# A change to a kernel

A Trainium2 kernel in raw Bass. Each change is traced through the code before it is run; then its result is given, and at the end why.

## The inputs

From the reference program:

~~~python
D_MODEL = 1024
BATCH = 1
SEQ = 256
DEPTH = 2
N_A_LAYERS = DEPTH // 2
N_B_LAYERS = DEPTH - N_A_LAYERS
D_FF = 2816
FFN_HALF = 0.5
EPS = 1e-6
MEM_TOKENS = 256
MEM_HEADS = 4
MEM_HEAD_DIM = 64
MEM_WIDTH = MEM_HEADS * MEM_HEAD_DIM
MIX_WIDTH = D_MODEL - MEM_WIDTH
CONV_CH = MIX_WIDTH
CONV_WIDTH = 3
MLA_HEADS = 6
QK_NOPE_DIM = 128
QK_ROPE_DIM = 64
QK_HEAD_DIM = QK_NOPE_DIM + QK_ROPE_DIM
V_HEAD_DIM = 128
Q_LORA_RANK = 384
KV_LORA_RANK = 256
ROPE_THETA = 10000.0
Q_BLOCK = 128
MEM_LEN = 256
D_RG = 1024
RG_BLOCKS = 4
RG_BLOCK = D_RG // RG_BLOCKS
RG_C = 8.0
CONV_W = 4
D_ML = 1024
ML_HEADS = 4
ML_HEAD_DIM = D_ML // ML_HEADS
ML_CHUNK = 128
D_XA = 1024
XA_HEADS = 4
XA_HEAD_DIM = D_XA // XA_HEADS
N_BRANCH = 3
N_IN = 2 * D_RG + 2 * D_ML + 2 * ML_HEADS + D_XA + N_BRANCH * D_MODEL
D_FF_2 = 3584
N_EXPERTS = 8
TOP_K = 2
MOE_BLOCK = 128
N_DENSE = (DEPTH + 1) // 2
N_MOE = DEPTH // 2
_drawn_inputs = setup_inputs
def setup_inputs(seed=0):
    out = dict(first_inputs(seed))
    for name, value in second_inputs(seed + 1).items():
        if name != "x":
            out[name + "_2"] = value
    return out
def setup_inputs(seed=0):
    import zlib
    import numpy as np
    out = dict(_drawn_inputs(seed))
    spreads = {}
    factors = {'mem_norm_g': 8.0,
     'g_mem_q': 8.0,
     'g_mem_k': 8.0,
     'g_q_lora': 8.0,
     'g_q_nope': 8.0,
     'g_q_rope': 8.0,
     'kv_norm_g': 6.234,
     'g_ckv': 7.4,
     'g_k_nope': 8.0,
     'g_k_rope': 8.0,
     'conv_rg_b_2': 182.032,
     'rg_b_a_2': 200.0,
     'rg_b_x_2': 200.0,
     'conv_ml_b_2': 11.475,
     'ml_b_i_2': 64.0,
     'ml_norm_g_2': 23.34,
     'mem_norm_g_2': 8.0,
     'b_merge_2': 3.699,
     'router_b_2': 39.36,
     'conv_rg_w_2': 22.352,
     'rg_w_a_2': 64.0,
     'rg_w_x_2': 64.0,
     'rg_lambda_2': 64.0,
     'norm_ffn_g_2': 8.0,
     'w_br_rg_2': 8.0}
    for name, (base, spread) in spreads.items():
        noise = np.random.default_rng([zlib.crc32(name.encode()), seed]).standard_normal(out[name].shape)
        drawn = base * np.exp(spread * noise) if base else spread * noise
        out[name] = jnp.asarray(drawn.astype(out[name].dtype))
    for name, factor in factors.items():
        out[name] = (out[name] * factor).astype(out[name].dtype)
    return out
~~~

## The kernel

This version passes the check below. Parts that the changes do not touch are left out, as marked.

~~~python
from contextlib import ExitStack
import numpy as np
import concourse.bass as bass
from concourse import mybir
F32 = mybir.dt.float32
F32R = mybir.dt.float32r
I32 = mybir.dt.int32
ACT = mybir.ActivationFunctionType
ALU = mybir.AluOpType
AXX = mybir.AxisListType.X
PARTS = 128
TOK = 256
TT = TOK // PARTS
D = 1024
KT = D // PARTS
# ... lines 16 to 19 left out
CT = CONV_CH // PARTS
MLA_HEADS, NOPE, ROPE, VHD = 6, 128, 64, 128
# ... lines 22 to 27 left out
CHUNK = 512
NCHUNK = D_FF2 // CHUNK
UNIT = 16 * PARTS
BODY = 6
RING = 3
# ... lines 33 to 54 left out
        at += n
    return plan, start, at
PLAN, START, DENSE_UNITS = unit_plan()
# ... lines 58 to 68 stand in the diff
    out = []
    for name, n in PLAN:
        if name == "conv_in":
            out += [(name, 0, 1), ("memkv0", 0, 2), (name, 1, n - 1)]
        elif name == "mla_in":
            out += [("dkv", 0, 1), ("kr", 0, 1), (name, 0, 3), ("memkv1", 0, 2), ("uk", 0, 1), ("kv0", 0, 1), ("uv", 0, 1),
                    ("kv0", 1, 1), ("uq", 0, 1), ("kv0", 2, 1), ("uq", 1, 1), ("kv0", 3, 2)]
        elif name[:2] == "kv":
# ... lines 77 to 81 left out
AT = {name: [] for name, n in PLAN}
# ... lines 83 to 88 left out
ORDERED = len(STREAM)
SPLIT = [is_parted(name) for name in UNIT_OF]
RANK = [sum(SPLIT[:u]) for u in range(ORDERED + 1)]
# ... lines 92 to 95 left out
ROTATES = [rotates(name) for name in UNIT_OF]
SLOT = [sum(ROTATES[:u]) for u in range(ORDERED + 1)]
# ... lines 98 to 106 left out
EXPERT_UNITS = 6 * NCHUNK
def param_plan():
    cols = [("norm_g", 6 * KT), ("mem_norm_g", 2 * KT), ("g_mem_q", 2), ("g_mem_k", 2), ("conv_w", 3 * CT),
# ... lines 110 to 122 left out
def const_plan():
    cols = [("ident", PARTS), ("ones", 256), ("blocks", PARTS), ("rot", PARTS), ("before", PARTS),
# ... lines 125 to 164 left out
    def add(self, name, n):
        self[name] = self.get(name, 0) + n
        return self[name]
    def now(self, name):
        return self.get(name, 0)
def two_blocks(nc, stream, experts, params, consts, positions, x_in, mem1, mem2, out):
    mem2_in = mem2
    ctx = ExitStack()
    with ctx:
        def sb(name, shape, dt=F32):
            return ctx.enter_context(nc.sbuf_tensor(name, shape, dt))
        def sem(name):
            return ctx.enter_context(nc.semaphore(name))
        ring = sb("ring", [PARTS, RING, UNIT])
        half_hi = sb("half_hi", [PARTS, HALVES, HALF], F32R)
        half_lo = sb("half_lo", [PARTS, HALVES, HALF], F32R)
        h_hi = sb("h_hi", [PARTS, KT, TOK], F32R)
# ... lines 182 to 192 stand in the diff
        con = sb("con", [PARTS, CONST_COLS])
        rs = sb("rs", [PARTS, 6 * TOK])
        sg = sb("sg", [PARTS, 2, 512])
        hid = sb("hid", [PARTS, 2, 512])
        at_s, at_p = hid[:, 0, :], hid[:, 1, :]
        at_t = sb("at_t", [PARTS, 512])
        small = sb("small", [PARTS, 6])
        gate_w = sb("gate_w", [PARTS, 2 * KT, 32 + HEADS])
# ... lines 201 to 208 left out
        bank = [ctx.enter_context(nc.psum_tensor(f"bank{i}", [PARTS, 512], F32)) for i in range(8)]
        def page(i, tiles=KT, width=TOK):
# ... lines 211 to 223 left out
        unit_full = [sem(f"unit_full{i}") for i in range(RING)]
        unit_done = sem("unit_done")
# ... lines 226 to 229 left out
        lo_ready = sem("lo_ready")
# ... lines 231 to 237 left out
        expert_full = [sem(f"expert_full{i}") for i in range(BODY - RING)]
# ... lines 239 to 250 left out
        mem_loaded = sem("mem_loaded")
# ... lines 252 to 256 left out
        normed = sem("normed")
# ... lines 258 to 270 left out
        y_ready = sem("y_ready")
        mix_in = sem("mix_in")
        rope_done = sem("rope_done")
        rope_read = sem("rope_read")
# ... lines 275 to 314 left out
        sc_out = sem("sc_out")
        moe_x = sem("moe_x")
# ... lines 317 to 322 stand in the diff
        def wait(eng, s, value):
            if type(value) is int and value <= 0:
# ... lines 325 to 329 left out
            def did(self, ins):
                ins.then_inc(self.s, 1)
                self.n = self.n + 1
            def wait(self):
                wait(self.eng, self.s, self.n)
        def wait_read(eng, p):
            eng.wait_ge(bank_read[p % 3], p // 3 + 1)
# ... lines 337 to 353 left out
        def two(b):
            return b[:, :].rearrange("p (m t) -> p m t", m=2)
        def tokens(i, width):
            return page_of[i][:, 0:TT * width].rearrange("p (m c) -> p m c", m=TT)
        EU0 = ORDERED
# ... lines 359 to 369 left out
        sin_t, cos_t = angle[:, 1, :], angle[:, 2, :]
        c_kv, c_q, q_nope = page(7)[:, 0:2, :], page(7)[:, 2:5, :], page(9, MLA_HEADS)
        q_rope, q_rot = page(3)[:, 0:3, :], page(3)[:, 3:6, :]
        rs_flat, sg_flat = rs, sg[:, :, :].rearrange("p a b -> p (a b)")
# ... lines 374 to 382 stand in the diff
        ml_c, ml_q, ml_k, ml_v = page(3), page(11), page(4), tokens(5, D)
        ml_h = ml_y = ml_q
# ... lines 385 to 388 left out
        ye_hi, ye_lo = (a[:, :, :].rearrange("p a b -> p (a b)") for a in (hid_hi, hid_lo))
# ... lines 390 to 395 left out
        w_hi = [expert_parts[:, i, 0:UNIT] for i in range(RING)]
        w_lo = [expert_parts[:, RING, 0:UNIT], expert_parts[:, RING + 1, 0:UNIT],
                half_lo[:, 0:2, :].rearrange("p h c -> p (h c)")]
        @block.sync
        def _(sp):
            def first_unit(s):
                sp.dma_start(ring[:, s, :], stream[STREAM[s], :, :]).then_inc(unit_full[s], 16)
            sp.dma_start(X, x_in).then_inc(x_loaded, 16)
            sp.dma_start(par[:, 0:GAINS], params[:, 0:GAINS]).then_inc(gains_loaded, 16)
            first_unit(0)
            first_unit(1)
            sp.dma_start(con[:], consts).then_inc(loaded, 16)
            first_unit(2)
            sp.dma_start(par[:, GAINS:], params[:, GAINS:]).then_inc(loaded, 16)
            sp.dma_start(mem_raw, mem1).then_inc(mem_in, 16)
            def reload(u, r=0):
                if SPLIT[u - RING]:
                    sp.wait_ge(lo_ready, 2 * BODY * r + 2 * (RANK[u - RING] + 1))
                else:
                    sp.wait_ge(unit_done, BODY * r + (u - RING + 1))
                at = STREAM[u] if type(r) is int else bass.ds(BODY * r + STREAM[u], 1)
                sp.dma_start(ring[:, u % RING, :], stream[at, :, :]).then_inc(unit_full[u % RING], 16)
            for u0, n in stretches():
                loops = n // BODY if n >= 2 * BODY else 0
                if loops:
                    with sp.Fori(0, loops) as r:
# ... lines 422 to 425 left out
            def expert_in(s, r):
                full = unit_full[s] if s < RING else expert_full[s - RING]
                sp.dma_start(expert_ring[s], experts[s if type(r) is int else bass.ds(BODY * r + s, 1), :, :]).then_inc(full, 16)
# ... lines 429 to 439 stand in the diff
            with sp.Fori(1, EXPERTS * EXPERT_UNITS // BODY) as r:
                for s in range(BODY):
                    expert_load(s, r)
            sp.wait_ge(cnt_ready, 1)
            passes = sp.value_load(cnt[0:1, 0:1], min_val=EXPERTS, max_val=2 * EXPERTS)
            with sp.If(passes > EXPERTS):
                with sp.Fori(0, EXPERTS * EXPERT_UNITS // BODY) as r:
                    for s in range(BODY):
                        expert_load(s, r, EXPERTS * EXPERT_UNITS)
            sp.wait_ge(final_ready, 1)
            sp.dma_start(out, H).then_inc(stored, 16)
            sp.wait_ge(stored, 16)
        @block.gpsimd
        def _(pool):
            pool.dma_start(angle[:, 0, :].bitcast(I32), positions).then_inc(pos_loaded, 16)
            def low(u, r=0):
                for s in range(2):
                    h = 2 * RANK[u] + s
                    pool.wait_ge(hi_ready, 2 * BODY * r + (h + 1))
                    nc.gpsimd.tensor_tensor(half_lo[:, h % HALVES, :], ring[:, u % RING, s * HALF:(s + 1) * HALF],
                                            half_hi[:, h % HALVES, :].bitcast(F32), ALU.subtract).then_inc(lo_ready, 1)
# ... lines 461 to 475 left out
        def _(pe):
            t = Tally()
            mm = nc.tensor.matmul
            def unit(u, r=0):
                pe.wait_ge(unit_full[u % RING], 16 * (BODY // RING) * r + 16 * (u // RING + 1))
                return ring[:, u % RING, :]
            def half(u, s, r=0):
                h = 2 * RANK[u] + s
                pe.wait_ge(lo_ready, 2 * BODY * r + (h + 1))
                return half_hi[:, h % HALVES, :], half_lo[:, h % HALVES, :]
            def products(dst, w_hi, w_lo, x_hi, x_lo, start, stop, shared=False):
                mm(dst, w_hi, x_hi, start=start, stop=False, skip_group_check=shared)
                mm(dst, w_hi, x_lo, start=False, stop=False, skip_group_check=shared)
                return mm(dst, w_lo, x_hi, start=False, stop=stop, skip_group_check=shared)
            def split_columns(b, u, r=0, fresh=False):
                for m in range(2):
                    w_hi, w_lo = half(u, m, r)
                    for k in range(KT):
                        if fresh and m == 0 and k == KT // 2:
                            pe.wait_ge(h_split, 2 * t.now("split"))
                        cols = slice(k * PARTS, (k + 1) * PARTS)
# ... lines 497 to 505 stand in the diff
                            k = 4 * s + i
# ... lines 507 to 517 stand in the diff
                w_hi, w_lo = half(u, m)
                for k in range(KT):
                    cols = slice(k * PARTS, (k + 1) * PARTS)
                    last = products(b[:, m * 256:m * 256 + 256], w_hi[:, cols], w_lo[:, cols], h_hi[:, k, :],
                                    h_lo[:, k, :], k == 0, k == KT - 1)
                last.then_inc(first_done if m == 0 else unit_done, 1)
            def opening(first, second=None):
                n = t.add("entry", 1)
                parts = [first + (0,), first + (1,)] + ([second + (0,)] if second else [])
# ... lines 527 to 535 left out
                for i, (b, u, m) in enumerate(parts):
                    w_hi, w_lo = half(u, m)
                    for k in range(KT):
                        if n > 1 and i == 0 and k % 2 == 0:
                            pe.wait_ge(xg_hi, 4 * n - 4 + k // 2 + 1)
                        cols = slice(k * PARTS, (k + 1) * PARTS)
                        dst = b[:, m * 256:m * 256 + 256]
# ... lines 543 to 545 left out
                for i, (b, u, m) in enumerate(parts):
                    w_hi, w_lo = half(u, m)
# ... lines 548 to 552 left out
                    last.then_inc(first_done if m == 0 else unit_done, 1)
# ... lines 554 to 566 left out
            def project_opening(units):
                pairs = []
                for u in units[:2]:
                    p = SLOT[u]
                    wait(pe, bank_read[p % 3], p // 3)
# ... lines 572 to 584 stand in the diff
                        continue
                    w = unit(u)
                    for m in range(2):
                        for k in range(KT):
                            cols = w[:, k * 256:(k + 1) * 256]
                            if token_major:
                                last = mm(b[:, m * 256:m * 256 + 256], src[:, k, m * PARTS:(m + 1) * PARTS], cols,
                                          start=k == 0, stop=k == KT - 1)
                            else:
                                last = mm(b[:, m * 256:m * 256 + 256], cols[:, m * PARTS:(m + 1) * PARTS], src[:, k, :],
                                          start=k == 0, stop=k == KT - 1)
                    last.then_inc(unit_done, 1)
# ... lines 597 to 621 left out
            def wait_normed():
                pe.wait_ge(normed, t.now("norm"))
            def ffn(u0, nf, beside=None):
                h0 = t.now("hid")
                pair = ffn_banks(u0)
# ... lines 627 to 629 left out
                def down(i, u, r=0):
                    pe.wait_ge(hid_ready, 2 * r + (h0 + i + 1))
                    for k in range(2):
                        w_hi, w_lo = half(u, k, r)
                        for m in range(KT):
                            cols = slice(m * PARTS, (m + 1) * PARTS)
# ... lines 636 to 640 left out
                        last.then_inc(first_done if k == 0 else unit_done, 1)
# ... lines 642 to 647 left out
                wait_last_read(pe, u0, pair[1][0])
# ... lines 649 to 660 left out
            def attention(heads, pieces, value, dv_tiles, dv, between=None, after=None, first=None):
# ... lines 662 to 680 left out
                def values(h):
                    pe.wait_ge(pt_ready, t.now("head"))
                    wait(pe, y_ready, t.now("y"))
                    for j in range(dv_tiles):
                        lo = 64 * (h % 2) if dv == 64 else 0
# ... lines 686 to 819 left out
            def values(h):
                pe.wait_ge(pt_ready, t.now("head"))
                wait(pe, y_ready, t.now("y"))
# ... lines 823 to 832 left out
            pe.wait_ge(normed, mem_k_normed)
# ... lines 834 to 842 left out
            pe.wait_ge(rope_read, t.now("rope"))
# ... lines 844 to 850 left out
            pe.wait_ge(y_ready, t.now("y"))
            project(Y_mla, AT["out1"])
            ffn(AT["ffn11"][0], D_FF // 256)
            for l in range(2):
                U = {name[:-1]: AT[name] for name, n in PLAN if name[-1] == str(l) and name[:2] != "ff"}
                if l == 0:
                    project(mem2, U["kv"][5:7], token_major=True)
                    stream_norm()
# ... lines 859 to 865 stand in the diff
                    project(None, U["kv"][4:8], token_major=True, parts=mem2_parts)
                pe.wait_ge(h_split, 2 * t.add("split", 1))
# ... lines 868 to 872 left out
                project(H, U["xq"])
                pe.wait_ge(abs_ready, 2 + l)
                wait_read(pe, SLOT[U["xq"][3]])
# ... lines 876 to 880 left out
                def block_diagonal(src, u):
# ... lines 882 to 889 left out
                    last.then_inc(unit_done, 1)
                    t.add("quad", 1)
                pe.wait_ge(y_ready, t.now("y"))
# ... lines 893 to 900 left out
                last.then_inc(unit_done, 1)
# ... lines 902 to 925 left out
                def ml_sums(h, n):
# ... lines 927 to 931 left out
                    for s in range(TT):
                        mm(bank[7][:, 0:TOK], ones, at_t[:, s * TOK:(s + 1) * TOK], start=s == 0, stop=s == TT - 1)
# ... lines 934 to 937 left out
                for h in range(HEADS):
                    project(H, U["mo"][h:h + 1])
                    pe.wait_ge(w_ready, n + h)
# ... lines 941 to 963 stand in the diff
                pe.wait_ge(xg_ready, j + 1)
                for k in (2 * j, 2 * j + 1):
# ... lines 966 to 969 left out
            def turn_x(j):
                if turned_in[j] < 3:
                    wait_last_read(pe, ORDERED, turned_in[j])
                for m in range(TT):
                    for i in range(2):
# ... lines 975 to 984 stand in the diff
            pe.wait_ge(sum_ready, 1)
            for c in range(TT):
# ... lines 987 to 1013 left out
            def scatter(n):
                pe.wait_ge(ye_ready, n + 1)
                for j in range(4):
                    for m in range(2):
                        cols = slice((2 * j + m) * PARTS, (2 * j + m + 1) * PARTS)
# ... lines 1019 to 1026 left out
            with pe.Fori(0, passes) as n:
                def expert_half(u, s, c):
                    pe.wait_ge(moe_lo, 2 * EXPERT_UNITS * n + 24 * c + (2 * u + s + 1))
                    return w_hi[u % RING], w_lo[u % RING]
                def columns(u, b, c=0):
                    for k in range(KT):
                        if k % 2 == 0:
                            hi, lo = expert_half(u + k // 4, k // 2 % 2, c)
                        cols = slice((k % 4) * CHUNK, (k % 4 + 1) * CHUNK)
                        last = products(b[:, :], xs_hi[:, k, :], xs_lo[:, k, :], hi[:, cols], lo[:, cols], k == 0, k == KT - 1)
                        if k % 4 == 3:
                            last.then_inc(unit_done, 1)
# ... lines 1039 to 1044 left out
                def down(i, u, c=0):
                    pe.wait_ge(ht_ready, NCHUNK * n + 2 * c + (i + 1))
                    for k in range(4):
                        hi, lo = expert_half(u + k // 2, k % 2, c)
                        rows_k = slice(k * SLOTS, (k + 1) * SLOTS)
                        for s in range(2):
                            cols = slice((k % 2) * D + s * 512, (k % 2) * D + (s + 1) * 512)
                            last = products(bank[5 + s][:, :], hT_hi[:, i % 2, rows_k], hT_lo[:, i % 2, rows_k],
                                            hi[:, cols], lo[:, cols], i == 0 and k == 0, i == NCHUNK - 1 and k == 3)
                        if k % 2:
                            last.then_inc(unit_done, 1)
# ... lines 1056 to 1083 left out
        def _(act):
            t = Tally()
            steps = Steps(act, act_step)
            def squares(src, nk):
                nc.scalar.activation(SQ[:, 0:nk, :], src[:, 0:nk, :], ACT.Square).then_inc(sq_ready, 1)
            def roots(nk, gs, dim, dst=rs, at=0, guard=True):
                t.add("norm", 1)
                if guard:
                    wait(act, normed, t.now("norm") - 1)
# ... lines 1093 to 1105 left out
            def hi(u, s, h, r=0):
                act.wait_ge(unit_full[u % RING], 16 * (BODY // RING) * r + 16 * (u // RING + 1))
                nc.scalar.activation(half_hi[:, h % HALVES, :], ring[:, u % RING, s * HALF:(s + 1) * HALF],
                                     ACT.Copy).then_inc(hi_ready, 1)
# ... lines 1110 to 1113 left out
            def first_half(u):
                act.wait_ge(first_done, RANK[u] + 1)
                feed(2 * RANK[u] + 1, u - 1 + RING)
            def second_half(u, work=None):
                act.wait_ge(unit_done, u + 1)
# ... lines 1119 to 1121 left out
            def done(u, work=None):
                if SPLIT[u]:
                    first_half(u)
                second_half(u, work)
            def step(u0, j, r, work=None):
                def ahead(g):
                    hi(u0 + g // 2, g % 2, 2 * RANK[u0] + g, r)
                act.wait_ge(first_done, BODY * r + (RANK[u0] + j + 1))
                ahead(2 * j + 3)
                act.wait_ge(unit_done, BODY * r + (u0 + j + 1))
# ... lines 1132 to 1144 left out
            def opening(g, u0):
                for j in range(4):
                    if j == 2 and u0 == 0:
                        feed(1 - HALVES, u0)
                    x_high(g, j)
# ... lines 1150 to 1158 stand in the diff
            def ffn(u0, nf, beside=None, then=None):
                h0 = t.now("hid")
                def silu(i, r=0):
                    act.wait_ge(gate_scaled, 2 * r + (h0 + i + 1))
                    nc.scalar.activation(sg[:, i % 2, :], sg[:, i % 2, :], ACT.Silu).then_inc(sg_ready, 1)
                def chunk(i):
                    done(u0 + 3 * i - 1)
# ... lines 1166 to 1192 left out
            def attention(heads, between=None, first=None):
# ... lines 1194 to 1202 left out
                for h in range(heads):
# ... lines 1204 to 1206 left out
                    nc.scalar.activation(at_t[:, :], bank[6][:, :], ACT.Copy).then_inc(pt_ready, 1)
# ... lines 1208 to 1216 left out
            def gain(name, i):
                return lambda k: P(name, i * KT + k)
# ... lines 1219 to 1222 left out
            def mem_squares():
                act.wait_ge(mem_in, 16)
                nc.scalar.activation(SQ[:, :, :], mem_raw[:, :, :], ACT.Square).then_inc(sq_ready, 1)
                act.dma_start(mem2, mem2_in).then_inc(mem_loaded, 16)
# ... lines 1227 to 1328 left out
            for i, dim in ((0, NOPE), (1, ROPE)):
                cols = slice(2 * MLA_HEADS * i, 2 * MLA_HEADS * (i + 1))
# ... lines 1331 to 1352 left out
            for l in range(2):
# ... lines 1354 to 1370 left out
                nc.scalar.activation(h_hi[:, 0:4, :], H[:, 0:4, :], ACT.Copy).then_inc(h_hi_ready, 1)
                act.wait_ge(normed, t.now("norm"))
                nc.scalar.activation(h_hi[:, 4:8, :], H[:, 4:8, :], ACT.Copy).then_inc(h_hi_ready, 1)
# ... lines 1374 to 1393 left out
                def quads(w_, copy):
                    act.wait_ge(unit_done, U[w_][0] + 1)
# ... lines 1396 to 1408 left out
                def weights(n):
                    act.wait_ge(wi_ready, n)
                    nc.scalar.activation(at_p[:, :], at_s[:, :], ACT.Exp).then_inc(we_ready, 1)
# ... lines 1412 to 1429 left out
                for h in range(HEADS):
# ... lines 1431 to 1435 left out
                    if h == 1:
                        for i in range(KT):
                            last = nc.scalar.activation(rg_r[:, i, :], rg_r[:, i, :], ACT.Tanh,
                                                        scale=lamt[:, 6, l * KT + i:l * KT + i + 1])
                        steps.did(last)
                    if h == 2:
# ... lines 1442 to 1449 stand in the diff
                wait(act, normed, t.add("norm", 1) - 1)
                for j in (0, 2):
                    act.wait_ge(ss_ready, t.add("rs", 1))
                    nc.scalar.activation(rs[:, j * TOK:(j + 2) * TOK], bank[3][:, 0:2 * TOK], ACT.Sqrt,
# ... lines 1454 to 1472 stand in the diff
            nc.scalar.activation(rt[:, 6, 0:TT], bank[3][:, 0:TT], ACT.Sqrt, bias=C("eps"), scale=1.0 / D).then_inc(tok_root, 1)
            def high(u, c=0, n=0):
                loads = (16 * EXPERT_UNITS // BODY) * n + (12 * 16 // BODY) * c + 16 * (u // BODY + 1)
                if u % BODY < RING:
# ... lines 1477 to 1483 stand in the diff
            def x2_out(j):
                act.wait_ge(xt_done, j + 1)
                for m in range(TT):
                    last = nc.scalar.activation(x2[:, m, 2 * j * PARTS:(2 * j + 2) * PARTS],
                                                bank[turned_in[j]][:, m * TOK:(m + 1) * TOK], ACT.Copy, scale=rt[:, 6, m:m + 1])
# ... lines 1489 to 1504 left out
            def ye_high(n):
                act.wait_ge(gt_ready, n + 1)
                act.wait_ge(unit_done, EXPERT_UNITS * n + EU0)
# ... lines 1508 to 1510 left out
            def expert(n, more):
                def silu(i, c=0):
                    act.wait_ge(unit_done, EXPERT_UNITS * n + 12 * c + (EU0 + (2 if i == 0 else 6 * i)))
# ... lines 1514 to 1516 left out
                def turned(i, c=0):
                    act.wait_ge(ht_done, NCHUNK * n + 2 * c + (i + 1))
                    nc.scalar.activation(hT_hi[:, i % 2, :], bank[4][:, :], ACT.Copy).then_inc(ht_hi_ready, 1)
# ... lines 1520 to 1546 left out
        def _(dve):
# ... lines 1548 to 1550 left out
            def did(ins):
                steps.did(ins)
                steps.wait()
            def tick(s, n=1, at=0):
                v.memset(mark[:, at:at + 1], 0.0).then_inc(s, n)
# ... lines 1556 to 1575 left out
            def both(a, n=2):
                return a.unsqueeze(1).broadcast_to([PARTS, n, TOK])
# ... lines 1578 to 1590 left out
            def ffn(u0, nf, scale, beside=()):
                h0 = t.now("hid")
                pair = ffn_banks(u0)
# ... lines 1594 to 1701 left out
            def gain(name, i):
                return lambda k: P(name, i * KT + k)
# ... lines 1704 to 1794 left out
            def convolution(j):
# ... lines 1796 to 1804 left out
                pair = conv_y[:, 2 * j:2 * j + 2, :]
# ... lines 1806 to 1857 left out
            dve.wait_ge(unit_done, AT["kr"][0] + 1)
# ... lines 1859 to 1865 left out
            dve.wait_ge(unit_done, u[2] + 1)
# ... lines 1867 to 1880 left out
            for m in range(4):
                dve.wait_ge(q_squared, 4 + m // 2)
                dst, g = (q_nope[:, 5, :], "g_q_nope") if m == 0 else (q_rope[:, m - 1, :], "g_q_rope")
# ... lines 1884 to 1888 left out
            def score(h):
# ... lines 1890 to 1895 left out
                else:
                    i, r = 2 * (h - MEM_HEADS), bank[n % 2]
                    for q in range(TT):
                        cols = slice(q * TOK, (q + 1) * TOK)
# ... lines 1900 to 1902 left out
                    for q in range(TT):
                        cols, j = slice(q * TOK, (q + 1) * TOK), 2 * MLA_HEADS + i + q
# ... lines 1905 to 1915 left out
            def put(h):
# ... lines 1917 to 1922 left out
                last.then_inc(y_ready, 1)
            t.add("head0", t.now("head"))
            score(0)
            score(1)
# ... lines 1927 to 1936 stand in the diff
                if h + 1 < MEM_HEADS + MLA_HEADS:
                    weigh(h + 1)
# ... lines 1939 to 1941 left out
            add_x(AT["out1"], gain("norm_g", 5))
            ffn(AT["ffn11"][0], D_FF // 256, 0.5)
            t.add("quad", 4)
            for l in range(2):
# ... lines 1946 to 1955 left out
                for j in range(4):
                    wait_read(dve, SLOT[U["mu"][j]])
# ... lines 1958 to 1968 left out
                def gate_rows(h):
# ... lines 1970 to 1977 left out
                    if h == 3:
                        did(v.tensor_tensor(row(0), row(3), row(5), ALU.subtract))
                        did(v.tensor_tensor_scan(row(6), one, row(0), 0.0, ALU.mult, ALU.max))
                        did(v.tensor_scalar(row(1), row(6), -1.0, None, ALU.mult))
# ... lines 1982 to 1988 stand in the diff
                         lambda i: P("conv_rg_b", l * KT + i), rg_c).then_inc(mix_in, 1)
                def exponents(n):
                    dve.wait_ge(ml_done, n)
                    v.scalar_tensor_tensor(at_s[:, :], bank[4][:, :], 0.0, C("causal_t"), ALU.min, ALU.add)\
# ... lines 1993 to 1995 left out
                for h in range(HEADS):
                    n = n0 + h
                    dve.wait_ge(we_ready, n)
                    v.tensor_tensor(at_t[:, :], at_p[:, :], bank[5][:, :], ALU.mult).then_inc(w_ready, 1)
# ... lines 2000 to 2009 left out
                wait_read(dve, SLOT[U["mo"][3]])
                v.tensor_tensor(ml_h[:, :, :], ml_h[:, :, :], mo[:, :, :], ALU.mult).then_inc(ml_ready, 1)
                def first(j):
                    p = SLOT[U["brx"][j]]
# ... lines 2014 to 2033 stand in the diff
                did(v.scalar_tensor_tensor(rg_r[:, :, :], rg_a[:, :, :], 1.0, rg_r[:, :, :], ALU.add, ALU.mult))
                did(v.tensor_tensor(rg_i[:, :, :], rg_i[:, :, :], rg_r[:, :, :], ALU.mult))
# ... lines 2036 to 2047 stand in the diff
                    last.then_inc(xg_ready, 1)
                    dve.wait_ge(router_sq, j + 1)
                    if j == 2:
# ... lines 2051 to 2064 left out
            lg, rank, chosen, ew, gate = rt[:, 0, :], rt[:, 1, :], rt[:, 2, :], rt[:, 3, :], rt[:, 6, :]
# ... lines 2066 to 2085 left out
            def low(u, c=0, n=0):
                for s in range(2):
                    dve.wait_ge(moe_hi, 2 * EXPERT_UNITS * n + 24 * c + (2 * u + s + 1))
                    v.tensor_tensor(w_lo[u % RING][:, s * HALF:(s + 1) * HALF], expert_ring[u % BODY][:, s * HALF:(s + 1) * HALF],
                                    w_hi[u % RING][:, s * HALF:(s + 1) * HALF].bitcast(F32), ALU.subtract).then_inc(moe_lo, 1)
# ... lines 2091 to 2125 left out
            def gathered(n, ahead):
                for half in range(2):
                    dve.wait_ge(gather_done, 2 * n + (2 * ahead + half + 1))
                    got, part = bank[2 + half][:, :].rearrange("p (k s) -> p k s", k=4), slice(4 * half, 4 * half + 4)
# ... lines 2130 to 2132 left out
            def taken(n):
                for s in range(2):
                    dve.wait_ge(ye_hi_ready, 2 * n + (s + 1))
                    cols = slice(s * 512, (s + 1) * 512)
# ... lines 2137 to 2239 left out
def kernel(**inputs):
# ... lines 2241 to 2313 left out
    got = r.results[0]["out"]
    return got.transpose(2, 1, 0).reshape(1, TOK, D)
~~~

## The check

Each version is built for the chip and then run in the instruction-level simulator with its race detector on. The run must end, and the outputs must be finite and agree with the reference within bounds. A version can fail by a data race, a semaphore race, a deadlock, NaN or inf, wrong values, a read of memory that it has not written, or a refusal by the build. The simulator fills memory that was never written with NaN and refuses most reads of bytes that still belong to an earlier tile. The race detector takes semaphore waits and drains, with what follows from them, as order. Queue order serves between TensorE's matmuls and transposes, except in the row-tile case below; on another engine it does not order a compute instruction's write after an earlier compute instruction's read, whatever the distance. It also counts as data races, when nothing orders them, two engines on one PSUM bank and 32-partition quadrant, reads included; two matmuls from different row tiles of one tiling mode into one bank and quadrant; and two Pool instructions in which different Q7 cores both read or both write the same 16 partitions, the cores being counted from each operand's start partition. A wait on an engine's compute instruction covers its earlier compute instructions. Most reads of SBUF or PSUM bytes last written under another tensor's name are refused, padding included.

## Change 1, to the kernel above

~~~diff
--- before.py
+++ after.py
@@ -58,11 +58,11 @@
 def is_split(name):
     return name[:3] == "ffn" or name in ("conv_in", "mla_in") or name[:2] in ("xq", "gx", "ax", "ay", "gr", "mu", "mo", "gm")
 def is_parted(name):
-    return is_split(name) or name == "kv1"
+    return is_split(name) or name == "kv1" or name[:2] in ("br", "wo")
 def layer_order(l):
     runs = [("kv", 0, 8) if l else ("kv", 5, 3), ("mu", 0, 4), ("xq", 0, 4), ("ax", 0, 4), ("gx", 0, 4), ("wv", 0, 1), ("ay", 0, 1),
             ("wq", 0, 1), ("ay", 1, 1), ("wk", 0, 1), ("ay", 2, 1), ("wa", 0, 1), ("ay", 3, 1), ("mo", 0, 4),
-            ("brx", 0, 1), ("wx", 0, 1), ("brx", 1, 3), ("gr", 0, 4), ("gm", 0, 4), ("brr", 0, 4), ("brm", 0, 4),
+            ("brx", 0, 1), ("wx", 0, 1), ("brx", 1, 3), ("gr", 0, 4), ("gm", 0, 4), ("brm", 0, 4), ("brr", 0, 4),
             ("wo", 0, 4)]
     return [(f"{name}{l}", first, n) for name, first, n in runs]
 def unit_order():
@@ -182,11 +182,11 @@
         h_lo = sb("h_lo", [PARTS, KT, TOK], F32R)
         hid_hi = sb("hid_hi", [PARTS, 2, 512], F32R)
         hid_lo = sb("hid_lo", [PARTS, 2, 512], F32R)
-        kept = sb("kept", [PARTS, 7, KT * (TOK + 3)])
-        with nc.sbuf_tensor("lent", [PARTS, 5, KT * (TOK + 3)], F32) as lent:
+        kept = sb("kept", [PARTS, 6, KT * (TOK + 3)])
+        with nc.sbuf_tensor("lent", [PARTS, 2 * RING, KT * (TOK + 3)], F32) as lent:
             pass
-        expert_parts = sb("expert_parts", [PARTS, 2 * RING - 1, KT * (TOK + 3)], F32R)
-        kept_pages, lent_pages = (0, 1, 2, 3, 6, 7, 8), (4, 5, 9, 10, 11)
+        expert_parts = sb("expert_parts", [PARTS, 2 * RING, KT * (TOK + 3)], F32R)
+        kept_pages, lent_pages = (0, 1, 2, 3, 6, 7), (4, 5, 9, 10, 11, 8)
         page_of = {i: kept[:, kept_pages.index(i), :] for i in kept_pages}
         page_of.update({i: lent[:, lent_pages.index(i), :] for i in lent_pages})
         par = sb("par", [PARTS, PARAM_COLS])
@@ -317,6 +317,11 @@
         moe_sg = sem("moe_sg")
         moe_hid = sem("moe_hid")
         merged_ready = sem("merged_ready")
+        rg_made = sem("rg_made")
+        rg_high = sem("rg_high")
+        rg_split = sem("rg_split")
+        ml_high = sem("ml_high")
+        ml_split = sem("ml_split")
         final_ready = sem("final_ready")
         stored = sem("stored")
         block = ctx.enter_context(nc.Block())
@@ -374,9 +379,14 @@
         mem2 = page(4)
         def part(i):
             return expert_parts[:, lent_pages.index(i), 0:KT * TOK].rearrange("p (k t) -> p k t", k=KT)
+        def tiles(hi, lo):
+            return [[a[:, k, :] for k in range(KT)] for a in (hi, lo)]
         mem2_hi, mem2_lo = part(9), part(10)
+        yx_hi = [a[:, :, :].rearrange("p i (j t) -> p (i j) t", j=2) for a in (hid_hi, hid_lo)]
+        yx_parts = ([yx_hi[k // 4][:, k % 4, :] for k in range(KT)], tiles(part(8), part(8))[0])
+        ml_parts, rg_parts, merged_parts = tiles(part(4), part(11)), tiles(part(5), part(9)), tiles(part(4), part(10))
         xk, xv, xq, gx = page(5), tokens(6, D), page(8), page(10)
-        yx, merged = xq, gx
+        merged = gx
         ax, ay, gr = padded(9, KT, 3), page(7), page(3)
         mu, mo, gml = padded(7, KT, 3), page(3), page(8)
         rg_c, rg_r, rg_i, rg_a = page(6), page(9), page(5), page(1)
@@ -429,11 +439,11 @@
             def expert_load(s, r, before=0):
                 sp.wait_ge(moe_lo, 2 * BODY * r + 2 * (before + s - BODY + 1))
                 expert_in(s, r)
-            sp.wait_ge(merged_ready, 2)
+            sp.wait_ge(merged_ready, 2 * 4)
             for s in (3, 4):
                 expert_in(s, 0)
             for s in range(RING):
-                sp.wait_ge(unit_done, EU0 + s - RING + 1)
+                sp.wait_ge(lo_ready, 2 * (RANK[EU0 + s - RING] + 1))
                 expert_in(s, 0)
             sp.wait_ge(sum_ready, 1)
             expert_in(5, 0)
@@ -497,9 +507,11 @@
                         last = products(b[:, m * 256:m * 256 + 256], w_hi[:, cols], w_lo[:, cols], h_hi[:, k, :],
                                         h_lo[:, k, :], k == 0, k == KT - 1)
                     last.then_inc(first_done if m == 0 else unit_done, 1)
-            def parted(b, u, x_hi, x_lo, token_major):
+            def parted(b, u, x_hi, x_lo, token_major, ready=None):
                 for s in range(2):
                     w_hi, w_lo = half(u, s)
+                    if ready:
+                        ready(s)
                     for m in range(2):
                         dst = b[:, m * 256:(m + 1) * 256]
                         for i in range(4):
@@ -507,11 +519,11 @@
                             start, stop = s == 0 and m == 0 and i == 0, s == 1 and i == 3
                             if token_major:
                                 toks, cols = slice(m * PARTS, (m + 1) * PARTS), slice(i * 256, (i + 1) * 256)
-                                last = products(dst, x_hi[:, k, toks], x_lo[:, k, toks], w_hi[:, cols], w_lo[:, cols],
+                                last = products(dst, x_hi[k][:, toks], x_lo[k][:, toks], w_hi[:, cols], w_lo[:, cols],
                                                 start, stop, True)
                             else:
                                 cols = slice(i * 256 + m * PARTS, i * 256 + (m + 1) * PARTS)
-                                last = products(dst, w_hi[:, cols], w_lo[:, cols], x_hi[:, k, :], x_lo[:, k, :],
+                                last = products(dst, w_hi[:, cols], w_lo[:, cols], x_hi[k], x_lo[k],
                                                 start, stop, True)
                     last.then_inc(first_done if s == 0 else unit_done, 1)
             def column_half(b, u, m):
@@ -572,13 +584,13 @@
                     pairs.append((bank[p % 3], u))
                 opening(*pairs)
                 project(None, units[2:])
-            def project(src, units, token_major=False, fresh=False, parts=None):
+            def project(src, units, token_major=False, fresh=False, parts=None, ready=None):
                 for u in units:
                     p = SLOT[u]
                     b = bank[p % 3]
                     wait(pe, bank_read[p % 3], p // 3)
                     if parts:
-                        parted(b, u, parts[0], parts[1], token_major)
+                        parted(b, u, parts[0], parts[1], token_major, ready if u == units[0] else None)
                         continue
                     if SPLIT[u]:
                         split_columns(b, u, 0, fresh and u == units[0])
@@ -859,7 +871,7 @@
                     project(mem2, U["kv"][7:8], token_major=True)
                 else:
                     wait_normed()
-                    mem2_parts = (mem2_hi, mem2_lo)
+                    mem2_parts = tiles(mem2_hi, mem2_lo)
                     project(None, U["kv"][0:2], parts=mem2_parts)
                     stream_norm()
                     project(None, U["kv"][2:4], parts=mem2_parts)
@@ -941,23 +953,24 @@
                     if h + 1 < HEADS:
                         ml_scores(h + 1, n + h + 1)
                     ml_sums(h, n + h)
-                project(yx, U["brx"][0:1])
+                project(None, U["brx"][0:1], parts=yx_parts)
                 pe.wait_ge(so_ready, n + HEADS - 1)
                 block_diagonal(rg_c, U["wx"][0])
                 norm_round(0, 2)
-                project(yx, U["brx"][1:2])
+                project(None, U["brx"][1:2], parts=yx_parts)
                 norm_round(2, 2)
-                ml_normed = t.add("norm", 1)
-                project(yx, U["brx"][2:4])
+                t.add("norm", 1)
+                project(None, U["brx"][2:4], parts=yx_parts)
                 project(H, U["gr"])
                 project(H, U["gm"])
-                pe.wait_ge(y_ready, t.add("y", 1))
-                project(rg_r, U["brr"])
-                pe.wait_ge(normed, ml_normed)
-                project(ml_y, U["brm"])
-                pe.wait_ge(merged_ready, l + 1)
+                pe.wait_ge(ml_split, l + 1)
+                project(None, U["brm"], parts=ml_parts)
+                pe.wait_ge(rg_split, l + 1)
+                project(None, U["brr"], parts=rg_parts)
+                def merged_in(s):
+                    pe.wait_ge(merged_ready, 4 * l + 2 + 2 * s)
                 if l == 0:
-                    project(merged, U["wo"])
+                    project(None, U["wo"], parts=merged_parts, ready=merged_in)
                     ffn(AT["ffn2"][0], D_FF2 // 256, lambda: norm(KT, KT, ones))
             rw = P("router_w", 0, KT * EXPERTS).rearrange("p (k e) -> p k e", k=KT)
             def router(j):
@@ -975,10 +988,10 @@
                         last = nc.tensor.transpose(bank[turned_in[j]][:, (2 * m + i) * PARTS:(2 * m + i + 1) * PARTS],
                                                    H[:, 2 * j + i, m * PARTS:(m + 1) * PARTS], C("ident"))
                 last.then_inc(xt_done, 1)
-            project(merged, U["wo"][0:2])
+            project(None, U["wo"][0:2], parts=merged_parts, ready=merged_in)
             for j in range(2):
                 router(j)
-                project(merged, U["wo"][j + 2:j + 3])
+                project(None, U["wo"][j + 2:j + 3], parts=merged_parts)
             router(2)
             turn_x(0)
             turn_x(1)
@@ -1150,9 +1163,11 @@
                 feed(2 * RANK[u0], u0 - 1 + RING)
                 for j in range(4):
                     x_square(j)
-            def opening_by_units(g, u0):
+            def opening_by_units(g, u0, units=None):
                 for j in range(4):
-                    if j == 3:
+                    if units:
+                        done(units[j])
+                    elif j == 3:
                         feed(2 * RANK[u0], u0 - 1 + RING)
                     x_high(g, j)
                     x_square(j)
@@ -1442,8 +1457,6 @@
                         steps.wait()
                         nc.scalar.activation(rg_r[:, :, :], rg_r[:, :, :], ACT.Sqrt).then_inc(rg_ready, 1)
                 done(U["brx"][0])
-                if l == 0:
-                    act.dma_start(mem2, mem2_in).then_inc(mem_loaded, 16)
                 act.wait_ge(ml_ready, l + 1)
                 nc.scalar.activation(SQ[:, :, :], ml_h[:, :, :], ACT.Square).then_inc(sq_ready, 1)
                 quads("wx", lambda: recurrent(rg_i, "b_x"))
@@ -1454,19 +1467,25 @@
                                          bias=C("eps"), scale=1.0 / HD).then_inc(rs_ready, 1)
                 for j in range(1, 4):
                     done(U["brx"][j])
+                act.wait_ge(normed, t.now("norm"))
+                nc.scalar.activation(part(4), ml_y[:, :, :], ACT.Copy).then_inc(ml_high, 1)
                 for j in range(4):
                     read_out(U["gr"], j, gr, ACT.Sigmoid, lambda i: P("b_merge", (l * 3) * KT + i))
                 for j in range(4):
                     read_out(U["gm"], j, gml, ACT.Sigmoid, lambda i: P("b_merge", (l * 3 + 1) * KT + i))
+                act.wait_ge(rg_made, l + 1)
+                nc.scalar.activation(part(5), rg_r[:, :, :], ACT.Copy).then_inc(rg_high, 1)
+                for j in range(4):
+                    done(U["brm"][j])
                 for j in range(4):
                     done(U["brr"][j])
-                for j in range(4):
-                    done(U["brm"][j])
                 t.add("x", 1)
                 if l == 0:
-                    opening_by_units(gain("norm_ffn_g", 0), AT["ffn2"][0])
+                    opening_by_units(gain("norm_ffn_g", 0), AT["ffn2"][0], U["wo"])
+                    act.dma_start(mem2, mem2_in).then_inc(mem_loaded, 16)
                     ffn_x(AT["ffn2"][0], D_FF2 // 256, lambda: mem2_squares(1), mem_root)
             for j in range(4):
+                done(U["wo"][j])
                 act.wait_ge(x_ready, 4 * t.now("x") - 4 + j + 1)
                 nc.scalar.activation(SQ[:, 2 * j:2 * j + 2, :], X[:, 2 * j:2 * j + 2, :], ACT.Square).then_inc(router_sq, 1)
             act.wait_ge(tok_sum, 1)
@@ -1477,7 +1496,7 @@
                     act.wait_ge(unit_full[u % BODY], loads + 16 * (EU0 // RING))
                 else:
                     act.wait_ge(expert_full[u % BODY - RING], loads)
-                act.wait_ge(unit_done, EXPERT_UNITS * n + 12 * c + (EU0 + u - RING + 1))
+                act.wait_ge(unit_done, EXPERT_UNITS * n + 12 * c + (EU0 + max(u - RING + 1, 0)))
                 for s in range(2):
                     nc.scalar.activation(w_hi[u % RING][:, s * HALF:(s + 1) * HALF], expert_ring[u % BODY][:, s * HALF:(s + 1) * HALF],
                                          ACT.Copy).then_inc(moe_hi, 1)
@@ -1927,10 +1946,10 @@
             for i, n, b in ((0, 2, bank[6]), (2, 1, bank[7])):
                 dve.wait_ge(rope_done, t.add("rope", 1))
                 got, dst = b[:, 0:n * TOK].rearrange("p (i t) -> p i t", i=n), q_rot[:, i:i + n, :]
-                part = at_t[:, 0:n * TOK].rearrange("p (i t) -> p i t", i=n)
-                did(v.tensor_tensor(part, got, both(sin_t, n), ALU.mult))
+                swung = at_t[:, 0:n * TOK].rearrange("p (i t) -> p i t", i=n)
+                did(v.tensor_tensor(swung, got, both(sin_t, n), ALU.mult))
                 did(v.tensor_tensor(dst, q_rope[:, i:i + n, :], both(cos_t, n), ALU.mult))
-                v.tensor_tensor(dst, dst, part, ALU.add).then_inc(rope_read, 1)
+                v.tensor_tensor(dst, dst, swung, ALU.add).then_inc(rope_read, 1)
                 dve.wait_ge(rope_read, t.now("rope"))
             weigh(0)
             for h in range(MEM_HEADS + MLA_HEADS):
@@ -1982,7 +2001,9 @@
                         did(v.tensor_tensor(row(7), row(5), row(6), ALU.add))
                         v.tensor_scalar(row(2), row(7), -1.0, 88.0, ALU.mult, ALU.min).then_inc(rows_ready, 1)
                 def put(h):
-                    return v.tensor_copy(yx[:, 2 * h:2 * h + 2, :], two(bank[7]))
+                    hi = yx_hi[h // 2][:, 2 * (h % 2):2 * (h % 2) + 2, :]
+                    did(v.tensor_copy(hi, two(bank[7])))
+                    return v.tensor_tensor(part(8)[:, 2 * h:2 * h + 2, :], two(bank[7]), hi.bitcast(F32), ALU.subtract)
                 attention(HEADS, HD ** -0.5, None, put, None, gate_rows)
                 wait_read(dve, SLOT[U["ax"][3]])
                 convolve(ax, KT, 4, lambda tap, i: P("conv_rg_w", (l * 4 + tap) * KT + i),
@@ -2014,20 +2035,28 @@
                     dve.wait_ge(unit_done, U["brx"][j] + 1)
                     v.tensor_tensor(merged[:, 2 * j:2 * j + 2, :], two(bank[p % 3]), gx[:, 2 * j:2 * j + 2, :],
                                     ALU.mult).then_inc(bank_read[p % 3], 1)
-                def gated(name, gate):
+                def gated(name, gate, split=False):
                     for j in range(4):
+                        pair = slice(2 * j, 2 * j + 2)
                         p = SLOT[U[name][j]]
                         dve.wait_ge(unit_done, U[name][j] + 1)
                         v.tensor_tensor(at_s[:, :], two(bank[p % 3]).rearrange("p m t -> p (m t)"),
                                         gate[:, 2 * j:2 * j + 2, :].rearrange("p m t -> p (m t)"), ALU.mult)\
                          .then_inc(bank_read[p % 3], 1)
                         wait_read(dve, p)
-                        did(v.tensor_tensor(merged[:, 2 * j:2 * j + 2, :], merged[:, 2 * j:2 * j + 2, :],
-                                            at_s[:, :].rearrange("p (m t) -> p m t", m=2), ALU.add))
+                        more = at_s[:, :].rearrange("p (m t) -> p m t", m=2)
+                        if split:
+                            v.tensor_tensor(part(4)[:, pair, :], merged[:, pair, :], more, ALU.add)
+                        did(v.tensor_tensor(merged[:, pair, :], merged[:, pair, :], more, ALU.add))
+                        if split:
+                            v.tensor_tensor(part(10)[:, pair, :], merged[:, pair, :], part(4)[:, pair, :].bitcast(F32), ALU.subtract)\
+                             .then_inc(merged_ready, 1)
                 first(0)
                 norm(ml_h, KT, 2, lambda k: P("ml_norm_g", l * KT + k), ml_y)
                 for j in range(1, 4):
                     first(j)
+                dve.wait_ge(ml_high, l + 1)
+                v.tensor_tensor(part(11), ml_y[:, :, :], part(4).bitcast(F32), ALU.subtract).then_inc(ml_split, 1)
                 dve.wait_ge(quad_read, t.add("quad", 5))
                 did(v.tensor_tensor(rg_i[:, :, :], rg_i[:, :, :], rg_c[:, :, :], ALU.mult))
                 dve.wait_ge(rg_ready, l + 1)
@@ -2036,12 +2065,13 @@
                 for i in range(KT):
                     last = v.tensor_tensor_scan(rg_r[:, i, :], rg_a[:, i, :], rg_i[:, i, :], 0.0, ALU.mult, ALU.add)
                 did(last)
-                v.tensor_tensor(rg_r[:, :, :], rg_r[:, :, :], ay[:, :, :], ALU.mult).then_inc(y_ready, 1)
-                wait_read(dve, SLOT[U["gr"][3]])
-                gated("brr", gr)
+                v.tensor_tensor(rg_r[:, :, :], rg_r[:, :, :], ay[:, :, :], ALU.mult).then_inc(rg_made, 1)
+                dve.wait_ge(rg_high, l + 1)
+                v.tensor_tensor(part(9), rg_r[:, :, :], part(5).bitcast(F32), ALU.subtract).then_inc(rg_split, 1)
                 wait_read(dve, SLOT[U["gm"][3]])
                 gated("brm", gml)
-                tick(merged_ready)
+                wait_read(dve, SLOT[U["gr"][3]])
+                gated("brr", gr, True)
                 def router_in(j):
                     for k in (2 * j, 2 * j + 1):
                         last = v.tensor_scalar(H[:, k, :], X[:, k, :], P("norm_ffn_g", KT + k), None, ALU.mult)
~~~

### Trace

1. The hunks in order.
 - `is_parted` adds `br*` and `wo*`, altering `SPLIT`, `RANK` and the use of `half_hi`/`half_lo`. `layer_order` puts brm before brr.
 - `kept` goes 7 to 6 pages, `lent` and `expert_parts` 5 to 6. Page 8 moves to lent index 5.
 - Five semaphores are added: `rg_made`, `rg_high`, `rg_split`, `ml_high`, `ml_split`.
 - New views: `yx_parts` (hid_hi/hid_lo, part 8), `ml_parts` (4, 11), `rg_parts` (5, 9), `merged_parts` (4, 10).
 - SP waits `merged_ready` at 8, and `lo_ready` for the first expert ring slots.
 - PE: `parted` takes lists and a `ready` hook. brx, brm, brr and wo go through `parts=`.
 - ACT: `done(units[j])` in the opening, the mem2 DMA moved, high copies added, and `max(u - RING + 1, 0)` in `high`.
 - DVE: `part` renamed `swung`, `put` writes a split pair, `gated` gains `split`, low parts are computed, `merged_ready` is raised four times a layer.

2. Page budget. `lent_pages = (4, 5, 9, 10, 11, 8)` gives indices 0 to 5. Kept loses 2072 words per partition and the lent/expert region gains 2072, so the total is unchanged. `part(i)` uses 8 * 256 = 2048 words of 2072. `w_hi` takes indices 0 to 2 and `w_lo` takes 3 and 4. Index 5 (page 8) is in neither `w_hi` nor `w_lo`. This closes with no growth.

3. Split loads. Could the SP overwrite ring slots too early? For s = 0 to 2 it waits `lo_ready >= 2 * (RANK[EU0 + s - RING] + 1)`, which is both low halves of wo[1], wo[2], wo[3]. Each low half follows its `hi_ready`, so ACT's and Pool's reads of the slot are both over. PE reads only `half_hi` and `half_lo`. The body of `feed` is left out; its arguments in `first_half` and `second_half` come from RANK and follow the new split.

4. `yx_parts`. The rearrange of `[P, 2, 512]` with j = 2 gives `[P, 4, 256]`. `put(h)` for h = 0..3 writes `yx_hi[0]` tiles 0-1 and 2-3, then `yx_hi[1]` tiles 0-1 and 2-3. The list reads k // 4 and k % 4, the same places. The copy is inside `did(...)`, so the subtract that reads `hi` has its wait. The subtract has one PSUM input, bank 7, and one SBUF input, which is legal for VectorE. `part(8)[:, 2h:2h+2]` overlays xq of head h only, whose scores precede its values. ACT overwrites page 8 as `gml` only after `done(U["brx"][j])` for all j. Closed.

5. `ml_parts`. ACT waits `normed`, then copies `ml_y` (page 11) into part(4), which was `ml_k`. The attention reads of `ml_k` lie before brx, and the old code loaded mem2 into the same page at that point. DVE waits `ml_high >= l + 1` and writes `part(11)` from `ml_y`, the same bytes, in one elementwise instruction with equal patterns. PE waits `ml_split`. ACT's read of `ml_y` is over at `ml_high`. Closed.

6. `rg_parts`. The scan's last instruction is in `did(last)`, and the product with `ay` raises `rg_made`. ACT waits for it and writes part(5), old `rg_i`, last read by the scan. DVE waits `rg_high`, then writes part(9) over `rg_r` in place. PE waits `rg_split`. Queue order looks acyclic: ACT reaches `rg_made` after reading gr and gm, DVE needs neither brm nor brr before `rg_made`, and PE needs `ml_split`, which precedes it. Closed.

7. `merged_in`. At l = 0, s = 0 waits 2 and s = 1 waits 4; at l = 1 the values are 6 and 8. Half s reads k = 4s to 4s + 3, which are pairs 2s and 2s + 1. The counts match and SP's 8 is the total. brr is last, so part(4) as ml high is dead: `gated("brm", ...)` has already waited `unit_done` of brm[3].

8. The mem2 DMA into page 4 at l = 0. `opening_by_units(..., U["wo"])` runs `done(wo[3])` before the DMA. PE's reads of part(4) are finished, and DVE's read of part(4) precedes `merged_ready`, which precedes wo. Closed.

9. `high`. At n = 0, c = 0, u = 0 the wait was EU0 - 2 and is now EU0, which covers wo[3]'s read of part(4), the bytes of `w_hi[0]`. `half_lo` as `w_lo[2]` follows `moe_hi`. The calls of `high` are left out, so other u cannot be listed.

10. `gated(..., True)` on one trip, j = 0, pair 0:2:
 - I1: `at_s = bank * gate`, raises `bank_read`; `wait_read(dve, p)` orders it.
 - I2: `v.tensor_tensor(part(4)[:, pair, :], merged[:, pair, :], more, ALU.add)`, with no increment and no wait after it.
 - I3: `did(v.tensor_tensor(merged[:, pair, :], merged[:, pair, :], more, ALU.add))`, which writes `merged[:, pair, :]`.
 - I4: the subtract into part(10), raising `merged_ready`.
 Is I3's write of page 10 ordered after I2's read of the same bytes? Both are VectorE instructions back to back. `did` is `steps.did(ins)` followed by `steps.wait()`, so its wait falls after I3. Nothing lies between I2 and I3: no wait, no drain. The check states that queue order off TensorE does not order a write after an earlier read, whatever the distance. The Trainium skill on VectorE describes a DRAIN after each op, but warns it is not a data-visibility fence; the detector does not credit it either. This is an unordered read and write of `merged[:, 0:2, :]`.

11. Does anything else on the trip cover it? The wait after I3 covers I2 and I3 for I4, so I4's read of part(4) and its in-place write over `merged` are ordered, and next trip's write of `at_s` is ordered too. Only the I2/I3 pair is bare, and it recurs at j = 0..3 in both layers. In-place use inside I3 itself is one instruction and harmless. At j = 3 the pair is 6:8, with the same shape.

12. Values would probably be right on a strict pipeline, since I3 trails I2 element by element. The detector judges order, not values. No certain earlier deadlock or unwritten read was found: the bytes of each part that PE reads are written by its `expert_parts` name before PE reads them, and `merged` is last written through `lent` when I4 reads it.

13. Weighing: the buffer reuse, thresholds and name changes close. The unguarded write after read of `merged` in the split branch of `gated` is present on every schedule, first met at layer 0's brr[0]. The forecast is a data race report there.

Verdict before the run: it fails with a data race (chance of passing: 6 in 100).

### Result

The version passed the check.

## Why change 1 passed

A near version failed with a data race:

~~~text
RaceCondition: Single-core race (core 0)
WRITE(expert_parts) without proper synchronization with prior op WRITE(lent) that updates mem_loaded to 32, but this WRITE only waited on mem_loaded >= 16. The prior op is SDMA packets on HWDGE queue of Activation (qActDynamicHW) engines 0,1,2,3,4,5,6,7,8,9,10,11,12,13,14,15 (#1 on engine 0).
Prior Instruction I-15268 : ACT DMACopy out=[dt.float32@lent_set:[[12432, 128], [1, 2048]]] in=[dt.float32@mem2_set:[[2048, 128], [1, 2048]]] queue=qActDynamicHW mode=Copy oob_is_err=True cce_op=AluOpType.bypass single_packet=False ant_dge_precooked=True  update:S[mem_loaded]+=16
[cut]
~~~

From that version to this one:

~~~diff
--- before.py
+++ after.py
@@ -1458,6 +1458,4 @@
                         nc.scalar.activation(rg_r[:, :, :], rg_r[:, :, :], ACT.Sqrt).then_inc(rg_ready, 1)
                 done(U["brx"][0])
-                if l == 0:
-                    act.dma_start(mem2, mem2_in).then_inc(mem_loaded, 16)
                 act.wait_ge(ml_ready, l + 1)
                 nc.scalar.activation(SQ[:, :, :], ml_h[:, :, :], ACT.Square).then_inc(sq_ready, 1)
@@ -1485,4 +1483,5 @@
                 if l == 0:
                     opening_by_units(gain("norm_ffn_g", 0), AT["ffn2"][0], U["wo"])
+                    act.dma_start(mem2, mem2_in).then_inc(mem_loaded, 16)
                     ffn_x(AT["ffn2"][0], D_FF2 // 256, lambda: mem2_squares(1), mem_root)
             for j in range(4):
~~~

The riskiest place is page 4, which has two names. ACT's DMA writes `mem2` there as `lent`. ACT also writes `part(4)` there as `expert_parts`, for the high half of `ml_y`, and the split branch of `gated` later writes `part(4)` for the merged sum.

The near version issued the layer 0 DMA right after `done(U["brx"][0])`. ACT then reached `nc.scalar.activation(part(4), ml_y[:, :, :], ACT.Copy)`. Issuing a DMA does not complete it, and nothing waited for `mem_loaded` 32 before the write that the message reports. The message says this: `WRITE(expert_parts)` against prior `WRITE(lent)`, "only waited on mem_loaded >= 16". Its printed part names no second instruction, and the rest is cut. Likely that is the ACT copy, the first printed `part(4)` write after the DMA.

This version issues the DMA after `opening_by_units(..., U["wo"])`, whose `done(units[j])` covers all four wo units. By then PE has finished reading `merged_parts`, and DVE's read of `part(4)` precedes the `merged_ready` that PE waited for. No layer 0 write of `part(4)` follows. The deciding rule comes from the message and from the Trainium skill on DMA: only the full completion increment shows that the data has landed.

The trace in hindsight. The forecast was wrong. Steps 10, 11 and 13 called the pair in `gated` a race: `v.tensor_tensor(part(4)[:, pair, :], merged[:, pair, :], more, ALU.add)` followed by the `did(...)` that writes `merged[:, pair, :]`. The step applied the stated write-after-read rule without weighing that the second instruction itself reads the same `merged` bytes on the same engine before writing them. Likely the checker then orders the write against that later read only, but no message shows this, and the rule as worded does not predict the pass. The printed code showed the repeated read, though not that it would suffice. What the chip does with the pair was not run.

Step 9 said other values of u could not be listed. The formula is printed: at n = 0, c = 0, u = 1 moves from `EU0 - 1` to `EU0`, and u of 2 or more is unchanged. Step 8 had the deciding placement right, but step 13 gave it no weight.

To carry over. When a page gains a second tensor name, list every DMA into it and check that the next write under the other name waits for the full completion count, and that the DMA is issued only after the earlier uses under that name are over.
